# A change to a kernel

A Trainium2 kernel in Tile for eight cores. Each change is traced through the code before it is run; then its result is given, and at the end why.

## The inputs

From the reference program:

~~~python
D_MODEL = 1024
BATCH = 1
SEQ = 1024
DEPTH = 1
DN_HEAD_DIM = 128
DN_WIDTH = D_MODEL // 2
DN_HEADS = DN_WIDTH // DN_HEAD_DIM
SHORT_CONV = 4
GLA_VAL_DIM = 128
GLA_WIDTH = D_MODEL - DN_WIDTH
GLA_HEADS = GLA_WIDTH // GLA_VAL_DIM
GLA_KEY_DIM = GLA_VAL_DIM // 2
GLA_GATE_RANK = 16
GLA_TAU = 16.0
MIX_WIDTH = DN_WIDTH + GLA_WIDTH
IN_SPLITS = (DN_WIDTH, DN_WIDTH, DN_WIDTH, DN_WIDTH, DN_HEADS, DN_HEADS,
             GLA_HEADS * GLA_KEY_DIM, GLA_HEADS * GLA_KEY_DIM, GLA_WIDTH, GLA_WIDTH, GLA_GATE_RANK)
IN_WIDTH = sum(IN_SPLITS)
CHUNK = 64
D_FF = 2816
FFN_CONV = 3
ALPHA = (2.0 * DEPTH) ** 0.25
BETA_INIT = (8.0 * DEPTH) ** -0.25
EPS = 1e-6
kernel_name = "hybrid_deltanet_gla_convffn_deepnorm_adaln"
_first_inputs = setup_float32
_narrow_inputs = setup_float32
~~~

The reference program's inputs, by name, type and shape, before any split over the cores:

~~~text
x: bfloat16 [1, 1024, 1024]
c: bfloat16 [1, 1024]
ln0_g: bfloat16 [1024]
ln0_b: bfloat16 [1024]
w_ada: bfloat16 [1, 1024, 6144]
b_ada: bfloat16 [1, 6144]
w_in: bfloat16 [1, 1024, 3608]
dn_conv: bfloat16 [1, 4, 1536]
dn_a_log: bfloat16 [1, 4]
dn_dt_bias: bfloat16 [1, 4]
dn_norm_g: bfloat16 [1, 128]
gla_w_gate2: bfloat16 [1, 16, 256]
gla_b_gate: bfloat16 [1, 256]
gla_norm_g: bfloat16 [1, 128]
w_o: bfloat16 [1, 1024, 1024]
ln1_g: bfloat16 [1, 1024]
ln1_b: bfloat16 [1, 1024]
ffn_w_up: bfloat16 [1, 1024, 5632]
ffn_conv: bfloat16 [1, 3, 5632]
ffn_conv_b: bfloat16 [1, 5632]
ffn_w_down: bfloat16 [1, 2816, 1024]
ln2_g: bfloat16 [1, 1024]
ln2_b: bfloat16 [1, 1024]
~~~

## The kernel

This version passes the check below. Parts that the changes do not touch are left out, as marked.

~~~python
import numpy as np
import ml_dtypes
import concourse.bass as bass
from concourse import mybir
from concourse.libnrt import PhysicalAddress, get_dma_mask_from_physical, logical_to_physical_core_id
BF = mybir.dt.bfloat16
F32 = mybir.dt.float32
AF = mybir.ActivationFunctionType
ALU = mybir.AluOpType
AX = mybir.AxisListType
GROUPS = [list(range(8))]
ALPHA = 2.0 ** 0.25
EPS = 1e-6
NFF = 22
def input_shard_spec():
    r8 = ("core_a", "core_b", "hbm")
    hd = ("core_b", "hbm")
    return {
        "c": (None, r8),
        "w_ada": (None, r8, None),
        "dn_a_log": (None, hd),
        "gla_w_gate2": (None, None, hd),
        "gla_b_gate": (None, hd),
    }
LIMIT = 206 * 1024
LIFE = {
    "cf": (0, 1), "sumB": (4, 4), "xxx": (0, 0), "st": (0, 0), "mv": (0, 0), "hst": (0, 0), "lnv": (0, 0), "rs": (0, 0), "th": (0, 0), "sumA": (0, 0), "t8": (0, 0), "hTh": (0, 1), "rhs2": (0, 2), "brow": (0, 1), "yd": (0, 1), "spd": (0, 1), "junk2": (4, 4), "tb": (4, 5), "sso": (4, 4), "ft": (4, 4), "ftl": (4, 4), "st2": (7, 7), "y2": (7, 7),  "id0": (0, 9), "dum": (0, 0), "acs": (0, 0), "cb": (0, 7), "wupA": (0, 6), "wupB": (1, 6), "wdn": (5, 7), "wo": (4, 5),
    "r0T": (0, 5), "zg": (3, 4), "g2b": (0, 9), "b2b": (0, 9), "gtb": (0, 9),
    "wada": (0, 3), "xs": (0, 0), "xh": (0, 0), "xn": (0, 0), "xnh": (0, 0), "xr": (0, 4), "hT": (0, 3),
    "v1": (0, 0), "v2": (0, 0), "v3": (0, 4), "wqkv": (0, 1), "wgqk": (0, 3), "wzvg": (0, 3), "wgt": (0, 0),
    "ng": (0, 3), "diag": (0, 3), "gT": (0, 1), "ya": (0, 0), "sp": (0, 1), "laU": (0, 1), "dec": (0, 1),
    "dinc": (0, 3), "dstr": (0, 2), "E1": (0, 1), "E2": (0, 3), "E3": (0, 3), "E4": (0, 3), "pre": (0, 3),
    "KT": (1, 3), "QT": (1, 3), "K": (1, 3), "Q": (1, 3), "V": (1, 3), "vg": (0, 4), "sz": (0, 1),
    "qdm": (0, 3), "qd": (0, 4), "qg": (0, 4), "kdm": (0, 3), "gkT": (0, 3), "gkd": (0, 3), "gat": (0, 4),
    "Sx": (1, 4), "gS": (1, 3), "gSb": (1, 4), "sq": (1, 2), "sqT": (1, 2), "szv": (0, 3), "ez": (3, 3), "orow": (3, 4), "dfT": (3, 4), "gSin": (2, 4), "rxg": (2, 4), "kd": (1, 3), "vk": (1, 3), "deG": (1, 3),
    "N": (2, 2), "att": (2, 4), "SP": (3, 4), "rx": (3, 4), "Sin": (2, 4), "junk": (4, 4), "oz": (4, 4),
    "send": (4, 4), "recv": (2, 5), "oT": (4, 5), "dgt": (0, 0),
    "vv": (5, 5), "ony": (5, 5), "mean": (5, 5), "msq": (5, 5), "var": (5, 5), "rstd": (5, 5), "xc": (5, 5), "xt": (5, 6),
    "h1": (5, 6), "x1T": (5, 7), "act": (6, 7), "x1": (7, 7), "y2": (7, 7), "fin": (7, 8), "allo": (6, 8),
    "X4": (2, 3), "u": (3, 4), "nw": (3, 3), "AT": (3, 3), "QeT": (3, 4), "QPT": (3, 4),
}
def _consts():
    i = np.arange(128)
    r, c = i[:, None], i[None, :]
    up = (r <= c).astype(np.float32)
    gt = (r > c).astype(np.float32)
    one = np.ones((128, 128), np.float32)
    mid = np.broadcast_to((r <= 63), (128, 128)).astype(np.float32)
    f32 = np.concatenate(
        [up, gt, one, -(up - mid) / 16.0, -up / 16.0, -gt / 16.0], axis=1
    ).astype(np.float32)
    ident = np.eye(128, dtype=np.float32)
    def bd(k):
        return ((r // k) == (c // k)).astype(np.float32)
    masks = [ident, up, (r < c).astype(np.float32), bd(8)]
    for k in (8, 16, 32, 64):
        masks.append(-(bd(2 * k) - bd(k)) * up)
    b16 = np.concatenate(masks, axis=1).astype(ml_dtypes.bfloat16)
    fl = np.zeros((8, 128, 2), np.float32)
    for p in range(8):
        fl[p, :, 0] = 1.0 if p >= 4 else 0.0
        fl[p, :, 1] = 1.0 if p > 0 else 0.0
    return f32, b16, fl
def _route(arm, src, dst):
    base = arm.logical - arm.logical % 8
    a, b = (logical_to_physical_core_id(base + r, arm.pa.node_id) for r in (src, dst))
    p = PhysicalAddress.from_phys(b)
    return p.pnc, arm.pa.rid, get_dma_mask_from_physical(a, b)
def kernel(tc, ins, outs):
    nc = tc.nc
# ... lines 71 to 74 left out
    fl_d = nc.inline_tensor(flnp, name="cflag")
    pid = nc.partition_id()
    s = pid // 4
    h = pid % 4
    x = ins["x"][0]
    w_in = ins["w_in"][0].rearrange("(k p) n -> p k n", p=128)
    with tc.sbuf_pool(name="pers", bufs=1) as P, tc.psum_pool(name="ps", bufs=4) as PP:
        placed = []
        def ps(dt=F32, tag="mm"):
            return PP.tile([128, 2048 // (4 if dt == F32 else 2)], dt, name=tag, tag=tag)
        def pf(dt=F32):
            return ps(dt, "fl")
        def sb(name, shape, dt=BF, life=None):
            b, d = life or LIFE.get(name, (0, 9))
            n = 1
            for v_ in shape[1:]:
                n *= v_
            n = -(-n * (4 if dt == F32 else 2) // 64) * 64
            off = 0
            for o_, sz_, b_, d_ in sorted(placed):
                if b <= d_ and b_ <= d and off + n > o_ and o_ + sz_ > off:
                    off = o_ + sz_
            assert off + n <= LIMIT, (name, off, n, sorted(placed))
            placed.append((off, n, b, d))
            return P.tile(shape, dt, name=name, offset=off)
# ... lines 100 to 103 left out
        U, LG, ONE = cf[:, 0:128], cf[:, 128:256], cf[:, 256:384]
        UMU = cf[:, 384:640]
# ... lines 106 to 109 left out
        epst = sb("epst", [128, 1], F32)
        wupA = sb("wupA", [128, 4, 5632])
        wupB = sb("wupB", [128, 4, 5632])
        wdn = sb("wdn", [128, NFF, 1024])
        wo = sb("wo", [128, 8, 1024])
        r0T = sb("r0T", [128, 8, 160])
        zg = sb("zg", [128, 4, 2, 128])
# ... lines 117 to 121 left out
        def after(inst, others):
            inst = getattr(inst, "ins", inst)
            for o_ in others:
                tc.add_manual_dep(inst, getattr(o_, "ins", o_).name, mybir.DependencyInfo(mybir.DependencyClass.NoSync, mybir.DependencyReason.DATA), reason="table order")
        def table(name, others):
            after(nc.scalar.preload_act_table_set(name), others)
        exps, silus = [], []
        table("natural_log_exp_and_others", [])
        wada = sb("wadaA", [128, 2048], life=(0, 0))
        wadaB = sb("wada", [128, 4096])
        ccol = sb("ccol", [128, 1])
        xs = sb("xs", [128, 4, 1024])
        xh = sb("xh", [5, 1024])
        v1 = sb("v1", [64, 128])
        v1b = sb("v1b", [108, 128], life=(0, 0))
        v2 = sb("v2", [88, 128])
        v3 = sb("v3", [44, 128])
        wqkv = sb("wqkv", [128, 3, 8, 128])
        wgqk = sb("wgqk", [128, 8, 128])
        wzvg = sb("wzvg", [128, 8, 384])
        wgt = sb("wgt", [128, 8, 24])
# ... lines 143 to 146 left out
        ng = sb("ng", [128, 2, 128])
        q1, q2 = nc.sync, nc.scalar
        def rows(name):
            return ins[name].rearrange("o (j p) -> (o j) p", p=128) if len(ins[name].shape) == 2 else ins[name].rearrange("(j p) -> j p", p=128)
        nc.gpsimd.memset(halfm[:], -0.5)
# ... lines 152 to 166 left out
        q1.dma_start(out=xh[0:3, :], in_=x[509:512, :])
        q1.dma_start(out=xh[3:5, :], in_=x[bass.ds((pid * 128 + 1022) % 1024, 2), :])
        for c in range(2):
            q1.dma_start(out=xs[:, c, :], in_=x[bass.ds(s * 512 + c * 128, 128), :])
        q1.dma_start(out=wada[:, 0:2048], in_=ins["w_ada"][0][:, 0:2048])
# ... lines 172 to 176 left out
        q2.dma_start(out=ident, in_=id_d[:, :])
        def warm(n, src=None):
            pt = pf()
            for _ in range(n):
                nc.tensor.matmul(pt[:], dum[:, 0:128], dum[:] if src is None else src, start=True, stop=True)
# ... lines 182 to 186 left out
        with tc.manual_schedule(engines={mybir.EngineType.PE, mybir.EngineType.DVE, mybir.EngineType.Activation}):
# ... lines 188 to 193 left out
            xn = sb("xn", [128, 4, 1024])
            xnh = sb("xnh", [5, 1024])
# ... lines 196 to 200 left out
            lnv = sb("lnv", [128, 4], F32)
            def act_stats(src, n, mean, ssq, sm):
                nc.scalar.activation(acs[0:n, :], src, AF.Identity, accum_out=sm)
                nc.scalar.activation(mean, sm, AF.Copy, scale=-1.0 / 1024)
                nc.scalar.activation(acs[0:n, :], src, AF.Square, bias=mean, accum_out=ssq)
# ... lines 206 to 208 left out
            nc.gpsimd.tensor_scalar(xnh[:], xh[:], hst[:, 0:1], hst[:, 4:5], op0=ALU.add, op1=ALU.mult)
            def ada(j0, j1, name, gate, gate2=None):
                n = j1 - j0
                pt = ps()
                for j in range(j0, j1):
                    nc.tensor.matmul(pt[:, j - j0:j - j0 + 1], (wada if j < 16 else wadaB)[:, (j % 16 if j < 16 else j - 16) * 128:(j % 16 if j < 16 else j - 16) * 128 + 128], cond[:], start=True, stop=True)
                mine = sb("mine" + name, [128, n], F32, life=(0, 5))
                every = sb("every" + name, [128, 8, n], F32, life=(0, 5))
                nc.vector.tensor_copy(mine[:], pt[:, 0:n])
                if gate2 is not None:
                    nc.vector.tensor_copy(gate2, mine[:, 0:1])
                with tc.collective(replica_groups=GROUPS, shared_outs=[every[:]], sems=1) as cc:
                    cc.remote_dma_broadcast_einops(every[:], mine[:], remote_sem=cc.sems[0], repeat="R p f -> S p R f")
                    if gate is not None:
                        nc.gpsimd.tensor_copy(gate, mine[:, 0:1])
                    cc.wait_inc(cc.sems[0], 16, acquire=[every[:]])
                return every
            for c in range(2):
# ... lines 227 to 260 left out
            for c in range(2):
                nc.vector.tensor_scalar(xn[:, c, :], xs[:, c, :], mv[:, c, 0:1], rs[:, c:c + 1], op0=ALU.subtract, op1=ALU.mult)
            act_stats(xs[:, 3, :], 128, mv[:, 3, 0:1], mv[:, 3, 1:2], lnv[:, 3:4])
            nc.scalar.activation(lnv[:, 2:3], mv[:, 2, 1:2], AF.Ln, bias=epst[:])
            nc.scalar.activation(rs[:, 2:3], lnv[:, 2:3], AF.Exp, scale=-0.5)
            nc.vector.tensor_scalar(xn[:, 2, :], xs[:, 2, :], mv[:, 2, 0:1], rs[:, 2:3], op0=ALU.subtract, op1=ALU.mult)
            nc.scalar.activation(lnv[:, 3:4], mv[:, 3, 1:2], AF.Ln, scale=1.0 / 1024, bias=epst[:])
            nc.scalar.activation(rs[:, 3:4], lnv[:, 3:4], AF.Exp, scale=-0.5)
            ptk = [ps(BF) for _ in range(4)]
            pwm = pf()
            def trn(c):
                for k in range(8):
                    nc.tensor.transpose(ptk[k // 2][:, (k % 2) * 512 + c * 128:(k % 2) * 512 + (c + 1) * 128], xn[:, c, k * 128:(k + 1) * 128], ident)
            trn(0)
            trn(1)
            for _ in range(2):
                nc.tensor.matmul(pwm[:], dum[:, 0:128], xn[:, 1, 0:512], start=True, stop=True)
            trn(2)
            nc.vector.tensor_scalar(xn[:, 3, :], xs[:, 3, :], mv[:, 3, 0:1], rs[:, 3:4], op0=ALU.add, op1=ALU.mult)
            trn(3)
            pcv2 = pf(BF)
            nc.tensor.transpose(pcv2[:, 0:108], v1b[:], ident[0:108, 0:108])
            nc.tensor.transpose(pcv2[:, 128:216], v2[:], ident[0:88, 0:88])
            pth = pf(BF)
            pth3 = pth[:, 0:64].rearrange("p (k f) -> p k f", f=8)
            for k in range(8):
                nc.tensor.transpose(pth3[:, k, 0:5], xnh[:, k * 128:(k + 1) * 128], ident[0:5, 0:5])
            sumA = sb("sumA", [128, 16], F32)
            nc.vector.tensor_reduce(sumA[:], evA[:].rearrange("p r j -> p j r"), axis=AX.X, op=ALU.add)
# ... lines 290 to 299 left out
            nc.vector.tensor_copy(cv1[:, 64:124], pcv2[:, 0:60])
            hT = sb("hT", [128, 8, 512])
            hTh = sb("hTh", [128, 8, 4])
            def bc8(ap, n):
                return ap.unsqueeze(2).to_broadcast((128, 8, n))
            for k in range(8):
                if k in (0, 3, 6):
                    nc.scalar.activation(hT[:, k, :], ptk[k // 2][:, (k % 2) * 512:(k % 2) * 512 + 512], AF.Identity, bias=B1[:, k:k + 1], scale=S1[:, k:k + 1])
                else:
                    nc.vector.tensor_scalar(hT[:, k, :], ptk[k // 2][:, (k % 2) * 512:(k % 2) * 512 + 512], S1[:, k:k + 1], B1[:, k:k + 1], op0=ALU.mult, op1=ALU.add)
            xhT = sb("xhT", [128, 8, 5], F32)
            nc.vector.tensor_copy(xhT[:], pth3[:, :, 0:5])
            th = sb("th", [128, 8, 3], F32)
            nc.vector.tensor_tensor(th[:], xhT[:, :, 0:3], bc8(S1[:], 3), op=ALU.mult)
            nc.vector.tensor_tensor(hTh[:, :, 0:3], th[:], bc8(B1[:], 3), op=ALU.add)
        def f4(t):
            return t.rearrange("p c f -> p (c f)")
        def bc4(m, n=128):
            return m.unsqueeze(1).to_broadcast((m.shape[0], 4, n))
        gT = sb("gT", [25, 512], F32)
        rhs2 = sb("rhs2", [25, 72], F32)
        nc.gpsimd.memset(gT[:], 1.0)
        brow = sb("brow", [1, 72], F32)
        nc.gpsimd.memset(rhs2[:], 0.0)
        nc.gpsimd.memset(brow[:], 0.0)
        nc.gpsimd.tensor_scalar(rhs2[0:16, 0:64], wg2[:], -1.0, None, op0=ALU.mult)
        nc.gpsimd.tensor_copy(rhs2[0:24, 64:68], ident[0:24, 16:20])
        nc.gpsimd.tensor_scalar(rhs2[0:24, 68:72], ident[0:24, 20:24], -1.0, None, op0=ALU.mult)
        nc.gpsimd.tensor_scalar(brow[:, 0:64], gb[:], -1.0, None, op0=ALU.mult)
        nc.gpsimd.tensor_copy(brow[:, 64:68], dtb[:])
        nc.gpsimd.dma_start(out=rhs2[24:25, :], in_=brow[:])
        diag = sb("diag", [128, 12, 128])
        for i in (1, 0, 2):
            for j in range(4):
                nc.gpsimd.tensor_scalar(diag[:, 3 * j + i, :], ident, cv2[:, 88 + 3 * j + i:89 + 3 * j + i], None, op0=ALU.mult)
        xr = sb("xr", [128, 1024])
        nc.gpsimd.tensor_copy(xr[:], xn[:, bass.ds(h, 1), :].rearrange("p o f -> p (o f)"))
        pre = sb("pre", [128, 3, 516])
        def proj(i):
            pt = pf()
            for k in range(8):
                nc.tensor.matmul(pt[:], wqkv[:, i, k, :], hT[:, k, :], start=k == 0, stop=k == 7)
            if i:
                nc.vector.tensor_copy(pre[:, i, 4:516], pt[:])
            else:
                nc.scalar.copy(pre[:, i, 4:516], pt[:])
        vg = sb("vg", [128, 4, 128])
        sz = sb("szv", [128, 4, 256])
        def zvg(c):
            pt = pf()
            for k in range(8):
                nc.tensor.matmul(pt[:, 0:384], hT[:, k, c * 128:(c + 1) * 128], wzvg[:, k, :], start=k == 0, stop=k == 7)
            nc.vector.tensor_copy(vg[:, c, :], pt[:, 256:384])
            silus.append(nc.scalar.activation(sz[:, c, :], pt[:, 0:256], AF.Silu))
        KT = sb("KT", [128, 512])
        QT = sb("QT", [128, 512])
        K = sb("K", [128, 4, 128])
        Q = sb("Q", [128, 4, 128])
        V = sb("V", [128, 4, 128])
        def convT(i, dT):
            pt = pf()
            for j in range(4):
                nc.tensor.matmul(pt[:], diag[:, 3 * j + i, :], pre[:, i, 1 + j:513 + j], start=j == 0, stop=j == 3)
            silus.append(nc.scalar.activation(dT[:], pt[:], AF.Silu))
        def convR(i, dR):
            pt = pf()
            for c in range(4):
                for j in range(4):
                    nc.tensor.matmul(pt[:, c * 128:(c + 1) * 128], pre[:, i, 1 + j + 128 * c:129 + j + 128 * c], diag[:, 3 * j + i, :], start=j == 0, stop=j == 3)
            silus.append(nc.scalar.activation(f4(dR[:]), pt[:], AF.Silu))
        def rowsT(src, dR, E):
            pt = pf(BF)
            for c in range(4):
                nc.tensor.transpose(pt[:, c * 128:(c + 1) * 128], src[:, c * 128:(c + 1) * 128], ident)
            E(f4(dR[:]), pt[:, 0:512])
        ssn = sb("ssn", [128, 2, 4], F32)
        rn = sb("rn", [128, 2, 4], F32)
        ri = sb("ri", [128, 4], F32)
        cs = sb("cs", [128, 4], F32)
        onb = sb("onb", [128, 1])
        nc.gpsimd.memset(onb[:], 1.0)
        sqT = sb("sqT", [128, 2, 512])
        with tc.manual_schedule(engines={mybir.EngineType.PE}):
            pg = ps()
            for k in range(8):
                nc.tensor.matmul(pg[0:24, :], wgt[:, k, :], hT[:, k, :], start=k == 0, stop=k == 7)
            nc.scalar.copy(gT[0:24, :], pg[0:24, :])
            proj(1)
            pyd = ps()
            pyd4 = pyd[:, 0:32].rearrange("p (c f) -> p c f", f=8)
            for c in range(4):
                nc.tensor.matmul(pyd4[:, c, :], gT[:, c * 128:(c + 1) * 128], rhs2[:, 64:72], start=True, stop=True)
            yd = sb("yd", [128, 32], F32)
            spd = sb("spd", [128, 4, 8], F32)
            nea = sb("nea", [128, 1], F32)
            exps.append(nc.scalar.activation(nea[:], alog[:], AF.Exp))
            nc.scalar.activation(yd[:], pyd[:, 0:32], AF.Abs)
            nc.scalar.activation(yd[:], yd[:], AF.Exp, scale=-1.0)
            nc.scalar.activation(yd[:], yd[:], AF.Ln, bias=1.0)
            nc.vector.scalar_tensor_tensor(f4(spd[:]), pyd[:, 0:32], 0.0, yd[:], op0=ALU.max, op1=ALU.add)
# ... lines 400 to 402 left out
            nc.vector.tensor_scalar(la[:], spd[:, :, bass.ds(h, 1)].rearrange("p c o -> p (c o)"), nea[:], -1.0, op0=ALU.mult, op1=ALU.mult)
            laU = sb("laU", [128, 4, 128], F32)
            for c in range(0, 4, 2):
                nc.vector.tensor_tensor(laU[:, c:c + 2], U.unsqueeze(1).to_broadcast((128, 2, 128)), la[:, c:c + 2].unsqueeze(2).to_broadcast((128, 2, 128)), op=ALU.mult)
            nc.vector.tensor_copy(lb[:], spd[:, :, bass.ds(h + 4, 1)].rearrange("p c o -> p (c o)"))
            phh = pf()
            for i in range(3):
                for k in range(8):
                    nc.tensor.matmul(phh[:, i * 8:i * 8 + 3], wqkv[:, i, k, :], hTh[:, k, 0:3], start=k == 0, stop=k == 7)
            nc.vector.tensor_scalar(pre[:, :, 1:4], phh[:, 0:24].rearrange("p (i f) -> p i f", f=8)[:, :, 0:3], flag[:, 0:1], None, op0=ALU.mult)
            py = pf()
            py4 = py[:, 0:256].rearrange("p (c f) -> p c f", f=64)
            for c in range(4):
                nc.tensor.matmul(py4[:, c, :], gT[:, c * 128:(c + 1) * 128], rhs2[:, 0:64], start=True, stop=True)
            ya = sb("ya", [128, 256], F32, life=(0, 1))
            sp = sb("sp", [128, 4, 64], F32, life=(0, 1))
            nc.scalar.activation(ya[:], py[:, 0:256], AF.Abs)
            nc.scalar.activation(ya[:], ya[:], AF.Exp, scale=-1.0)
            nc.scalar.activation(ya[:], ya[:], AF.Ln, bias=1.0)
            nc.vector.scalar_tensor_tensor(f4(sp[:]), py[:, 0:256], 0.0, ya[:], op0=ALU.max, op1=ALU.add)
            proj(0)
            eG = sb("eG", [128, 12], F32)
            pd = ps()
            for c in range(4):
                nc.tensor.matmul(pd[:, c * 128:(c + 1) * 128], LG, laU[:, c, :], start=True, stop=True)
            pe = ps()
            nc.tensor.matmul(pe[:, 0:4], U, la[:], start=True, stop=True)
            nc.tensor.matmul(pe[:, 4:8], LG, la[:], start=True, stop=True)
            nc.tensor.matmul(pe[:, 8:12], ONE, la[:], start=True, stop=True)
            dec = sb("dec", [128, 4, 128])
            dinc = sb("dinc", [128, 4, 128])
            dstr = sb("dstr", [128, 4, 128])
            exps.append(nc.scalar.activation(f4(dec[:]), pd[:], AF.Exp))
            exps.append(nc.scalar.activation(beta[:], lb[:], AF.Exp, scale=-1.0))
            exps.append(nc.scalar.activation(eG[:], pe[:, 0:12], AF.Exp))
            nc.vector.tensor_tensor(dstr[:], dec[:], bc4(m_str), op=ALU.mult)
            E13 = sb("E1", [64, 4, 2, 128], F32, life=(0, 3))
            E2 = sb("E2", [64, 4, 128], F32)
            E4 = sb("E4", [128, 4, 64], F32)
# ... lines 442 to 467 left out
            N = sb("N", [128, 4, 128])
            att = sb("att", [128, 4, 128])
# ... lines 470 to 475 left out
        nc.vector.tensor_scalar(ssn[:, 1, :], pss[:, 4:8], EPS, None, op0=ALU.add)
        def nt(name):
            return sb(name, [128, 4, 128], life=LIFE.get(name, (2, 2)))
        ib = bc4(ident)
        ib2 = ident.unsqueeze(1).to_broadcast((128, 2, 128))
        T = {n: nt(n) for n in ("Nd", "NdT", "INdT", "N2", "A2", "N2T", "A4", "WT", "X0", "XT0", "Z0", "X1", "XT1", "X4")}
# ... lines 482 to 485 left out
        kd = sb("kd", [128, 4, 128])
        vk = sb("vk", [128, 4, 256])
        deG = sb("deG", [128, 4, 128])
# ... lines 489 to 492 left out
        rk, rq = rn[:, 0, :], rn[:, 1, :]
# ... lines 494 to 498 left out
        nc.gpsimd.tensor_tensor(ri[:], ssn[:, 0, :], rk, op=ALU.mult)
        def mm(g, lhs, rhs, eye=False):
            pt = ps()
            for i in range(2):
                c = 2 * g + i
                o_ = pt[:, i * 128:(i + 1) * 128]
                if eye:
                    nc.tensor.matmul(o_, ident, ident, start=True, stop=False)
                nc.tensor.matmul(o_, lhs[:, c, :], rhs[:, c, :], start=not eye, stop=True)
            return pt[:, 0:256].rearrange("p (c f) -> p c f", f=128)
        def inv(g):
            sl = slice(2 * g, 2 * g + 2)
            A, D = nc.scalar.copy, nc.vector.tensor_copy
            E, F = (A, D) if g == 0 else (D, A)
# ... lines 513 to 526 left out
            yield
            p4 = mm(g, T["N2T"], T["N2"], True)
            pw = mm(g, T["A2"], T["INdT"])
            E(T["A4"][:, sl], p4)
            F(T["WT"][:, sl], pw)
            yield
# ... lines 533 to 537 left out
            for i in range(4):
# ... lines 539 to 546 left out
                yield
        qdm = sb("qdm", [64, 4, 128])
        qd = sb("qd", [64, 4, 128])
        qg = sb("qg", [64, 4, 128])
        kdm = sb("kdm", [64, 4, 128])
        gkT = sb("gkT", [64, 512])
        gkd = sb("gkd", [128, 4, 64])
        gat = sb("gat", [128, 4, 128])
        nc.gpsimd.memset(gat[:], 0.0)
        Sx = sb("Sx", [128, 256])
        nc.gpsimd.memset(Sx[:], 0.0)
        gS = sb("gS", [64, 4, 128], F32)
        gSb = sb("gSb", [64, 4, 128])
        def filler():
            pq = pf()
            for k in range(8):
                nc.tensor.matmul(pq[:], wgqk[:, k, :], hT[:, k, :], start=k == 0, stop=k == 7)
                if k % 2:
                    yield
            nc.vector.scalar_tensor_tensor(qdm[:], pq[0:64, :].rearrange("p (c f) -> p c f", f=128), 0.125, E1, op0=ALU.mult, op1=ALU.mult)
            nc.vector.scalar_tensor_tensor(qd[:], pq[0:64, :].rearrange("p (c f) -> p c f", f=128), 0.125, E3, op0=ALU.mult, op1=ALU.mult)
            nc.scalar.copy(gkT[:], pq[64:128, :])
            nc.vector.tensor_tensor(f4(kdm[:]), gkT[:], f4(E2[:]), op=ALU.mult)
            pt = pf(BF)
            for cc_ in range(4):
                nc.tensor.transpose(pt[:, cc_ * 64:(cc_ + 1) * 64], gkT[:, cc_ * 128:(cc_ + 1) * 128], ident[0:64, 0:64])
            nc.vector.tensor_tensor(f4(gkd[:]), pt[:, 0:256], f4(E4[:]), op=ALU.mult)
            yield
        def run(gens):
            while gens:
                for g in list(gens):
                    try:
                        next(g)
                    except StopIteration:
                        gens.remove(g)
        run([inv(0), inv(1)])
        rowsT(KT, K, nc.scalar.copy)
        proj(2)
        convR(2, V)
        evB = ada(16, 48, "B", wupA[:, 0, 0:1])
        wup_d = ins["ffn_w_up"][0].rearrange("(k p) n -> p k n", p=128)
        wdn_d = ins["ffn_w_down"][0].rearrange("(k p) n -> p k n", p=128)
        for k in range(4):
            q1.dma_start(out=wupA[:, k, :], in_=wup_d[:, k, :])
        nc.gpsimd.tensor_tensor(br[:], beta[:], rk, op=ALU.mult)
        nc.gpsimd.tensor_tensor(rkl[:], rk, eG[:, 4:8], op=ALU.mult)
        nc.gpsimd.tensor_scalar(nbr[:], br[:], -1.0, None, op0=ALU.mult)
        nc.gpsimd.tensor_scalar(rqs[:], rq, 128.0 ** -0.5, None, op0=ALU.mult)
        for c in range(4):
            nc.gpsimd.tensor_scalar(vk[:, c, 128:256], K[:, c, :], eG[:, c:c + 1], None, op0=ALU.mult)
            nc.gpsimd.tensor_scalar(vk[:, c, 0:128], V[:, c, :], ri[:, c:c + 1], None, op0=ALU.mult)
            nc.gpsimd.tensor_scalar(kd[:, c, :], K[:, c, :], rkl[:, c:c + 1], None, op0=ALU.mult)
        for k in range(4):
            q1.dma_start(out=wupB[:, k, :], in_=wup_d[:, 4 + k, :])
        X = T["X4"]
        u = nt("u")
        nw = nt("nw")
        AT = nt("AT")
        QeT = nt("QeT")
        pu = []
        for c in range(4):
            pt = ps()
            nc.tensor.matmul(pt[:, 0:256], X[:, c, :], vk[:, c, :], start=True, stop=True)
            nc.scalar.activation(nw[:, c, :], pt[:, 128:256], AF.Identity, scale=nbr[:, c:c + 1])
            nc.vector.tensor_scalar(u[:, c, :], pt[:, 0:128], br[:, c:c + 1], None, op0=ALU.mult)
            nc.gpsimd.tensor_scalar(deG[:, c, :], ident, eG[:, c:c + 1], None, op0=ALU.mult)
        for c in range(4):
            pt = ps()
            nc.tensor.matmul(pt[:, 0:128], nw[:, c, :], kd[:, c, :], start=True, stop=True)
            nc.vector.scalar_tensor_tensor(AT[:, c, :], ident, eG[:, 8 + c:9 + c], pt[:, 0:128], op0=ALU.mult, op1=ALU.add)
        SP = sb("SP", [128, 3, 256])
        for c in range(4):
            pt = ps()
            nc.tensor.matmul(pt[:, 0:128], kd[:, c, :], u[:, c, :], start=True, stop=c == 0)
            if c == 0:
                nc.tensor.matmul(pt[:, 128:256], AT[:, 0, :], ident, start=True, stop=True)
            elif c < 3:
                nc.tensor.matmul(pt[:, 0:128], AT[:, c, :], SP[:, c - 1, 0:128], start=False, stop=True)
                nc.tensor.matmul(pt[:, 128:256], AT[:, c, :], SP[:, c - 1, 128:256], start=True, stop=True)
            else:
                nc.tensor.matmul(pt[:, 0:128], AT[:, c, :], SP[:, c - 1, 0:128], start=False, stop=True)
            if c < 3:
                nc.vector.tensor_copy(SP[:, c, :], pt[:, 0:256])
            else:
                nc.vector.tensor_copy(Sx[:, 0:128], pt[:, 0:128])
        rowsT(QT, Q, nc.scalar.copy)
        run([filler()])
        for c in range(4):
            zvg(c)
        table("natural_log_exp_and_others", silus)
        for c in range(4):
            if c:
                nc.gpsimd.tensor_tensor(Pg[:, c:c + 1], Pg[:, c - 1:c], E3[:, c - 1, 127:128], op=ALU.mult)
            else:
                nc.gpsimd.memset(Pg[:, 0:1], 1.0)
        pga = pf()
        p4 = pga[:].rearrange("p (c f) -> p c f", f=128)
        for c in range(4):
            nc.tensor.matmul(p4[0:64, c, :], kdm[:, c, 0:64], qdm[:, c, :], start=True, stop=True)
            nc.tensor.matmul(p4[64:128, c, 64:128], kdm[:, c, 64:128], qdm[:, c, 64:128], start=True, stop=True)
        pgs = pf()
        for c in range(4):
            nc.tensor.matmul(pgs[0:64, c * 128:(c + 1) * 128], gkd[:, c, :], vg[:, c, :], start=True, stop=True)
        nc.scalar.copy(gS[:, 0, :], pgs[0:64, 0:128])
        nc.scalar.copy(gSb[:, 0, :], pgs[0:64, 0:128])
        for c in range(1, 4):
            nc.vector.scalar_tensor_tensor(gS[:, c, :], gS[:, c - 1, :], E3[:, c, 127:128], pgs[0:64, c * 128:(c + 1) * 128], op0=ALU.mult, op1=ALU.add)
            if c < 3:
                nc.scalar.copy(gSb[:, c, :], gS[:, c, :])
            else:
                nc.scalar.copy(Sx[0:64, 128:256], gS[:, c, :])
        pkq = pf()
        for c in range(4):
            cc_ = slice(c * 128, (c + 1) * 128)
            nc.tensor.matmul(pkq[:, cc_], KT[:, cc_], QT[:, cc_], start=True, stop=True)
        for c in range(4):
            nc.scalar.activation(att[:, c, :], pkq[:, c * 128:(c + 1) * 128], AF.Identity, scale=rk[:, c:c + 1])
        g0a, b0a = sb("g0a", [128, 8], F32), sb("b0a", [128, 8], F32)
        nc.vector.tensor_scalar(g0a[:], g0, ALPHA, None, op0=ALU.mult)
        nc.vector.tensor_scalar(b0a[:], b0, ALPHA, None, op0=ALU.mult)
        pt = pf(BF)
        for k in range(8):
            nc.tensor.transpose(pt[:, k * 128:(k + 1) * 128], xr[:, k * 128:(k + 1) * 128], ident)
        for k in range(8):
            nc.scalar.activation(r0T[:, k, 0:128], pt[:, k * 128:(k + 1) * 128], AF.Identity, scale=g0a[:, k:k + 1], bias=b0a[:, k:k + 1])
        tr = sb("tr", [128, 8, 2], F32)
        nc.vector.tensor_tensor(tr[:], xhT[:, :, 3:5], bc8(g0a[:], 2), op=ALU.mult)
        nc.vector.tensor_tensor(r0T[:, :, 128:130], tr[:], bc8(b0a[:], 2), op=ALU.add)
        Sin = sb("Sin", [128, 256])
        nc.gpsimd.memset(Sin[:], 0.0)
        with tc.collective(replica_groups=GROUPS, shared_outs=[Sin[:]], sems=1, alternate_barrier_sems=True) as cc:
            for arm in tc.SwitchCoreId([mybir.EngineType.Pool], n=512):
                me = arm.logical % 8
                if me < 4:
                    pnc, rid, mask = _route(arm, me, me + 4)
                    cc.remote_dma(Sin[:], Sx[:], remote_sem=cc.sems[0], pid=pnc, routing_id=rid, dma_engine_mask=mask)
                else:
                    cc.wait_entry_barrier(synchronizes=[Sin[:]])
                    cc.wait_inc(cc.sems[0], bin(_route(arm, me - 4, me)[2]).count("1"), acquire=[Sin[:]])
        nc.gpsimd.tensor_copy(wo[:, 0, 0:1], Sx[:, 0:1])
        q1.dma_start(out=wo[:], in_=ins["w_o"][0].rearrange("(k p) n -> p k n", p=128))
        nc.vector.tensor_tensor(att[:], att[:], dinc[:], op=ALU.mult)
        for c in range(4):
            pt = ps()
            nc.tensor.matmul(pt[:, 0:128], Q[:, c, :], deG[:, c, :], start=True, stop=False)
            nc.tensor.matmul(pt[:, 0:128], nw[:, c, :], att[:, c, :], start=False, stop=True)
            (nc.scalar.copy if c % 2 else nc.vector.tensor_copy)(QeT[:, c, :], pt[:, 0:128])
        nc.vector.tensor_tensor(gat[0:64], p4[0:64], m_inc[0:64].unsqueeze(1).to_broadcast((64, 4, 128)), op=ALU.mult)
        nc.vector.tensor_tensor(gat[64:128, :, 64:128], p4[64:128, :, 64:128], m_inc[64:128, 64:128].unsqueeze(1).to_broadcast((64, 4, 64)), op=ALU.mult)
        nc.gpsimd.tensor_tensor(zg[:].rearrange("p c a f -> p c (a f)"), sz[:], ng[:].rearrange("p a f -> p (a f)").unsqueeze(1).to_broadcast((128, 4, 256)), op=ALU.mult)
        QPT = nt("QPT")
        for c in range(1, 4):
            pt = pf()
            nc.tensor.matmul(pt[:, 0:128], SP[:, c - 1, 128:256], QeT[:, c, :], start=True, stop=True)
            nc.scalar.copy(QPT[:, c, :], pt[:, 0:128])
        for c in range(4):
            nc.scalar.activation(qg[:, c, :], qd[:, c, :], AF.Identity, scale=Pg[:, c:c + 1])
        sumB = sb("sumB", [128, 32], F32)
        nc.vector.tensor_reduce(sumB[:], evB[:].rearrange("p r j -> p j r"), axis=AX.X, op=ALU.add)
        nc.vector.tensor_tensor(modB[:], sumB[:], b_adaT[:, 16:48], op=ALU.add)
        gt1, gtf1 = sb("gt1", [128, 8], F32), sb("gtf1", [128, 8], F32)
        S2, B2 = sb("S2", [128, 8], F32), sb("B2", [128, 8], F32)
        tb = sb("tb", [128, 8], F32)
        nc.vector.tensor_scalar(gt1[:], modB[:, 0:8], 1.0, None, op0=ALU.add)
        nc.vector.tensor_scalar(gtf1[:], modB[:, 24:32], 1.0, None, op0=ALU.add)
        gtb = sb("gtb", [128, 1024], life=(4, 7))
        dgt = sb("dgt", [128, 8, 128], life=(4, 5))
        for k in range(8):
            nc.gpsimd.tensor_scalar(dgt[:, k, :], ident, gtf1[:, k:k + 1], None, op0=ALU.mult)
# ... lines 716 to 721 left out
        oz = sb("oz", [128, 4, 256])
        dfT = sb("dfT", [128, 2, 4, 128])
        po = [pf() for _ in range(4)]
        for c in range(4):
            d, g = po[c][:, 0:128], po[c][:, 128:256]
            nc.tensor.matmul(d, att[:, c, :], u[:, c, :], start=True, stop=False)
            if c > 0:
                nc.tensor.matmul(d, QeT[:, c, :], SP[:, c - 1, 0:128], start=False, stop=False)
            nc.tensor.matmul(g, gat[:, c, :], vg[:, c, :], start=False, stop=False)
            if c > 0:
                nc.tensor.matmul(g, qd[:, c, :], gSb[:, c - 1, :], start=False, stop=False)
        for c in range(4):
            d, g = po[c][:, 0:128], po[c][:, 128:256]
            nc.tensor.matmul(d, (QPT if c else QeT)[:, c, :], Sin[:, 0:128], start=False, stop=False)
            nc.tensor.matmul(g, qg[:, c, :], Sin[0:64, 128:256], start=False, stop=True)
            nc.vector.tensor_tensor(oz[:, c, :], po[c][:, 0:256], zg[:, c].rearrange("p a f -> p (a f)"), op=ALU.mult)
            nc.scalar.activation(junk[:, 0, :], d, AF.Square, scale=rqs[:, c:c + 1], accum_out=sso[:, c, 0:1])
            if c % 2:
                nc.scalar.activation(junk[:, 1, :], g, AF.Square, accum_out=sso[:, c, 1:2])
            else:
                nc.vector.bn_stats(bst[:, c // 2, :], g)
                nc.vector.bn_aggr(bmv[:, c // 2, :], bst[:, c // 2, :])
        nc.vector.tensor_tensor(bmv[:, :, 0], bmv[:, :, 0], bmv[:, :, 0], op=ALU.mult)
        nc.vector.tensor_tensor(bmv[:, :, 0], bmv[:, :, 0], bmv[:, :, 1], op=ALU.add)
        nc.vector.tensor_scalar(sso[:, 0:4:2, 1], bmv[:, :, 0], 128.0, None, op0=ALU.mult)
        nc.scalar.activation(f4(ftl[:]), f4(sso[:]), AF.Ln, scale=1.0 / 128, bias=epst[:])
        nc.scalar.activation(f4(ft[:]), f4(ftl[:]), AF.Exp, scale=-0.5)
        nc.vector.tensor_tensor(ft[:, :, 0], ft[:, :, 0], rqs[:], op=ALU.mult)
        for c in range(4):
            nc.vector.tensor_scalar(dfT[:, 0, c, :], ident, ft[:, c, 0:1], None, op0=ALU.mult)
        for c in range(4):
            if c < 3:
                nc.scalar.activation(dfT[:, 1, c, :], ident, AF.Identity, scale=ft[:, c, 1:2])
            else:
                nc.gpsimd.tensor_scalar(dfT[:, 1, c, :], ident, ft[:, c, 1:2], None, op0=ALU.mult)
        pt = ps()
        for _ in range(6):
# ... lines 759 to 763 left out
        for j in range(2):
            pt = ps()
            for c in range(4):
                nc.tensor.matmul(pt[:, c * 128:(c + 1) * 128], oz[:, c, j * 128:(j + 1) * 128], dfT[:, j, c, :], start=True, stop=True)
            src = pt[:].rearrange("p (c f) -> p c f", f=128)
            E = nc.vector.tensor_copy if j else nc.scalar.copy
            E(send[:, :, j, 0:128], src)
            E(send[:, 1:4, j, 128:130], src[:, 0:3, 126:128])
            E(hal[:, j, 0:2], src[:, 3, 126:128])
        with tc.collective(replica_groups=GROUPS, shared_outs=[recv[:]], sems=2, alternate_barrier_sems=True) as cc:
            for arm in tc.SwitchCoreId([mybir.EngineType.Pool], n=512):
                me = arm.logical % 8
# ... lines 776 to 785 left out
                src_ = [b_ + r for r in range(4)] + ([0, 1, 2, 3] if me == 4 else [])
                cc.wait_inc(cc.sems[0], 2 * sum(bin(_route(arm, r, me)[2]).count("1") for r in src_), acquire=[recv[:]])
                cc.wait_inc(cc.sems[1], loc, acquire_for_writing=[send[:], hal[:]], block_collective=True)
        nc.gpsimd.tensor_copy(wdn[:, 0, 0:1], recv[:, 0, 0, 0:1])
        for k in range(0, NFF, 2):
# ... lines 791 to 804 left out
        pt = pf()
# ... lines 806 to 860 left out
        ring = {}
        def wk(nm):
            if nm not in ring:
                ring[nm] = [[sb("%s%d" % (nm, i_), [128, 128], life=(6, 6)) for i_ in range(4)], 0]
            lst = ring[nm]
            lst[1] += 1
            return lst[0][lst[1] % 4]
        act = sb("act", [128, NFF, 128])
        allo = sb("allo", [128, 8, 1024])
        fsil = []
        def conv(o_, j, dst):
            t0 = wk("t0")
            t1 = wk("t1")
            nc.scalar.activation(t0[:], o_[:, 2:130], AF.Identity, scale=cv3[:, j:j + 1], bias=fcb[:, j:j + 1])
            nc.vector.scalar_tensor_tensor(t1[:], o_[:, 1:129], cv2[:, 44 + j:45 + j], t0[:], op0=ALU.mult, op1=ALU.add)
            nc.vector.scalar_tensor_tensor(dst, o_[:, 0:128], cv2[:, j:j + 1], t1[:], op0=ALU.mult, op1=ALU.add)
# ... lines 877 to 893 left out
        pt = ps(BF)
# ... lines 895 to 899 left out
        q1.dma_start(out=g2b[:], in_=ins["ln2_g"][:, :].to_broadcast((128, 1024)))
        q1.dma_start(out=b2b[:], in_=ins["ln2_b"][:, :].to_broadcast((128, 1024)))
# ... lines 902 to 934 left out
        with tc.collective(replica_groups=GROUPS, shared_outs=[allo[:]], sems=3) as cc:
            for arm in tc.SwitchCoreId([mybir.EngineType.Pool], n=512):
# ... lines 937 to 940 left out
                if me == 0:
                    n = sum(bin(_route(arm, r, 0)[2]).count("1") for r in range(8))
                    for i, (a, b) in enumerate(cuts):
                        cc.wait_inc(cc.sems[i], n, acquire=[allo[:, :, a:b]])
        o3 = outs[0][0].rearrange("(r p) f -> p r f", p=128)
        for i, (a, b) in enumerate(cuts):
            (nc.sync if i % 2 else nc.scalar).dma_start(out=o3[:, :, a:b], in_=allo[:, :, a:b])
~~~

## The check

Each version is built for the chip and then run in the instruction-level simulator with its race detector on. The run must end, and the outputs must be finite and agree with the reference within bounds. A version can fail by a data race, a semaphore race, a deadlock, NaN or inf, wrong values, a read of memory that it has not written, or a refusal by the build. The simulator fills memory that was never written with NaN and refuses most reads of bytes that still belong to an earlier tile. Tile gives a tile its slot at its first write; tiles of one tag take their slots in the order in which the code first writes them, while other ready work may be reordered; a deadlock over slots is found when the kernel is built. The race detector takes semaphore waits and drains, with what follows from them, as order. Queue order serves between TensorE's matmuls and transposes, except in the row-tile case below; on another engine it does not order a compute instruction's write after an earlier compute instruction's read, whatever the distance. It also counts as data races, when nothing orders them, two engines on one PSUM bank and 32-partition quadrant, reads included; two matmuls from different row tiles of one tiling mode into one bank and quadrant; and two Pool instructions in which different Q7 cores both read or both write the same 16 partitions, the cores being counted from each operand's start partition. A wait on an engine's compute instruction covers its earlier compute instructions. Most reads of SBUF or PSUM bytes last written under another tensor's name are refused, padding included.

## Change 1, to the kernel above

~~~diff
--- before.py
+++ after.py
@@ -26,18 +26,18 @@
 LIFE = {
     "cf": (0, 1), "sumB": (4, 4), "xxx": (0, 0), "st": (0, 0), "mv": (0, 0), "hst": (0, 0), "lnv": (0, 0), "rs": (0, 0), "th": (0, 0), "sumA": (0, 0), "t8": (0, 0), "hTh": (0, 1), "rhs2": (0, 2), "brow": (0, 1), "yd": (0, 1), "spd": (0, 1), "junk2": (4, 4), "tb": (4, 5), "sso": (4, 4), "ft": (4, 4), "ftl": (4, 4), "st2": (7, 7), "y2": (7, 7),  "id0": (0, 9), "dum": (0, 0), "acs": (0, 0), "cb": (0, 7), "wupA": (0, 6), "wupB": (1, 6), "wdn": (5, 7), "wo": (4, 5),
     "r0T": (0, 5), "zg": (3, 4), "g2b": (0, 9), "b2b": (0, 9), "gtb": (0, 9),
-    "wada": (0, 3), "xs": (0, 0), "xh": (0, 0), "xn": (0, 0), "xnh": (0, 0), "xr": (0, 4), "hT": (0, 3),
-    "v1": (0, 0), "v2": (0, 0), "v3": (0, 4), "wqkv": (0, 1), "wgqk": (0, 3), "wzvg": (0, 3), "wgt": (0, 0),
-    "ng": (0, 3), "diag": (0, 3), "gT": (0, 1), "ya": (0, 0), "sp": (0, 1), "laU": (0, 1), "dec": (0, 1),
-    "dinc": (0, 3), "dstr": (0, 2), "E1": (0, 1), "E2": (0, 3), "E3": (0, 3), "E4": (0, 3), "pre": (0, 3),
-    "KT": (1, 3), "QT": (1, 3), "K": (1, 3), "Q": (1, 3), "V": (1, 3), "vg": (0, 4), "sz": (0, 1),
-    "qdm": (0, 3), "qd": (0, 4), "qg": (0, 4), "kdm": (0, 3), "gkT": (0, 3), "gkd": (0, 3), "gat": (0, 4),
-    "Sx": (1, 4), "gS": (1, 3), "gSb": (1, 4), "sq": (1, 2), "sqT": (1, 2), "szv": (0, 3), "ez": (3, 3), "orow": (3, 4), "dfT": (3, 4), "gSin": (2, 4), "rxg": (2, 4), "kd": (1, 3), "vk": (1, 3), "deG": (1, 3),
+    "wada": (0, 3), "xs": (0, 0), "xh": (0, 0), "xn": (0, 0), "xnh": (0, 0), "xr": (0, 4), "hT": (0, 4),
+    "v1": (0, 0), "v2": (0, 0), "v3": (0, 4), "wqkv": (0, 1), "wgqk": (0, 3), "wzvg": (0, 4), "wgt": (0, 0),
+    "ng": (0, 4), "diag": (0, 3), "gT": (0, 1), "ya": (0, 0), "sp": (0, 1), "laU": (0, 1), "dec": (0, 1),
+    "dinc": (0, 4), "dstr": (0, 2), "E1": (0, 1), "E2": (0, 3), "E3": (0, 3), "E4": (0, 3), "pre": (0, 3),
+    "KT": (1, 4), "QT": (1, 4), "K": (1, 3), "Q": (1, 4), "V": (1, 3), "vg": (0, 4), "sz": (0, 1),
+    "qdm": (0, 4), "qd": (0, 4), "qg": (0, 4), "kdm": (0, 4), "gkT": (0, 3), "gkd": (0, 3), "gat": (0, 4),
+    "Sx": (1, 4), "gS": (1, 3), "gSb": (1, 4), "sq": (1, 2), "sqT": (1, 2), "szv": (3, 4), "ez": (3, 3), "orow": (3, 4), "dfT": (3, 4), "gSin": (2, 4), "rxg": (2, 4), "kd": (1, 3), "vk": (1, 3), "deG": (1, 4),
     "N": (2, 2), "att": (2, 4), "SP": (3, 4), "rx": (3, 4), "Sin": (2, 4), "junk": (4, 4), "oz": (4, 4),
     "send": (4, 4), "recv": (2, 5), "oT": (4, 5), "dgt": (0, 0),
     "vv": (5, 5), "ony": (5, 5), "mean": (5, 5), "msq": (5, 5), "var": (5, 5), "rstd": (5, 5), "xc": (5, 5), "xt": (5, 6),
     "h1": (5, 6), "x1T": (5, 7), "act": (6, 7), "x1": (7, 7), "y2": (7, 7), "fin": (7, 8), "allo": (6, 8),
-    "X4": (2, 3), "u": (3, 4), "nw": (3, 3), "AT": (3, 3), "QeT": (3, 4), "QPT": (3, 4),
+    "X4": (2, 3), "u": (3, 4), "nw": (3, 4), "AT": (3, 3), "QeT": (3, 4), "QPT": (3, 4),
 }
 def _consts():
     i = np.arange(128)
@@ -345,11 +345,15 @@
                 nc.scalar.copy(pre[:, i, 4:516], pt[:])
         vg = sb("vg", [128, 4, 128])
         sz = sb("szv", [128, 4, 256])
-        def zvg(c):
+        def gv(c):
             pt = pf()
             for k in range(8):
-                nc.tensor.matmul(pt[:, 0:384], hT[:, k, c * 128:(c + 1) * 128], wzvg[:, k, :], start=k == 0, stop=k == 7)
-            nc.vector.tensor_copy(vg[:, c, :], pt[:, 256:384])
+                nc.tensor.matmul(pt[:, 0:128], hT[:, k, c * 128:(c + 1) * 128], wzvg[:, k, 256:384], start=k == 0, stop=k == 7)
+            nc.vector.tensor_copy(vg[:, c, :], pt[:, 0:128])
+        def zg_(c):
+            pt = pf()
+            for k in range(8):
+                nc.tensor.matmul(pt[:, 0:256], hT[:, k, c * 128:(c + 1) * 128], wzvg[:, k, 0:256], start=k == 0, stop=k == 7)
             silus.append(nc.scalar.activation(sz[:, c, :], pt[:, 0:256], AF.Silu))
         KT = sb("KT", [128, 512])
         QT = sb("QT", [128, 512])
@@ -583,10 +587,10 @@
         rowsT(KT, K, nc.scalar.copy)
         proj(2)
         convR(2, V)
-        evB = ada(16, 48, "B", wupA[:, 0, 0:1])
+        evB = ada(16, 48, "B", None)
         wup_d = ins["ffn_w_up"][0].rearrange("(k p) n -> p k n", p=128)
         wdn_d = ins["ffn_w_down"][0].rearrange("(k p) n -> p k n", p=128)
-        for k in range(4):
+        for k in range(1, 4):
             q1.dma_start(out=wupA[:, k, :], in_=wup_d[:, k, :])
         nc.gpsimd.tensor_tensor(br[:], beta[:], rk, op=ALU.mult)
         nc.gpsimd.tensor_tensor(rkl[:], rk, eG[:, 4:8], op=ALU.mult)
@@ -632,18 +636,12 @@
         rowsT(QT, Q, nc.scalar.copy)
         run([filler()])
         for c in range(4):
-            zvg(c)
-        table("natural_log_exp_and_others", silus)
+            gv(c)
         for c in range(4):
             if c:
                 nc.gpsimd.tensor_tensor(Pg[:, c:c + 1], Pg[:, c - 1:c], E3[:, c - 1, 127:128], op=ALU.mult)
             else:
                 nc.gpsimd.memset(Pg[:, 0:1], 1.0)
-        pga = pf()
-        p4 = pga[:].rearrange("p (c f) -> p c f", f=128)
-        for c in range(4):
-            nc.tensor.matmul(p4[0:64, c, :], kdm[:, c, 0:64], qdm[:, c, :], start=True, stop=True)
-            nc.tensor.matmul(p4[64:128, c, 64:128], kdm[:, c, 64:128], qdm[:, c, 64:128], start=True, stop=True)
         pgs = pf()
         for c in range(4):
             nc.tensor.matmul(pgs[0:64, c * 128:(c + 1) * 128], gkd[:, c, :], vg[:, c, :], start=True, stop=True)
@@ -655,12 +653,32 @@
                 nc.scalar.copy(gSb[:, c, :], gS[:, c, :])
             else:
                 nc.scalar.copy(Sx[0:64, 128:256], gS[:, c, :])
+        Sin = sb("Sin", [128, 256])
+        nc.gpsimd.memset(Sin[:], 0.0)
+        with tc.collective(replica_groups=GROUPS, shared_outs=[Sin[:]], sems=1, alternate_barrier_sems=True) as cc:
+            for arm in tc.SwitchCoreId([mybir.EngineType.Pool], n=512):
+                me = arm.logical % 8
+                if me < 4:
+                    pnc, rid, mask = _route(arm, me, me + 4)
+                    cc.remote_dma(Sin[:], Sx[:], remote_sem=cc.sems[0], pid=pnc, routing_id=rid, dma_engine_mask=mask)
+                else:
+                    cc.wait_entry_barrier(synchronizes=[Sin[:]])
+                    cc.wait_inc(cc.sems[0], bin(_route(arm, me - 4, me)[2]).count("1"), acquire=[Sin[:]])
+        nc.gpsimd.tensor_copy(wupA[:, 0, 0:1], Sx[:, 0:1])
+        nc.gpsimd.tensor_copy(wo[:, 0, 0:1], Sx[:, 0:1])
+        q1.dma_start(out=wupA[:, 0, :], in_=wup_d[:, 0, :])
+        q1.dma_start(out=wo[:], in_=ins["w_o"][0].rearrange("(k p) n -> p k n", p=128))
         pkq = pf()
         for c in range(4):
             cc_ = slice(c * 128, (c + 1) * 128)
             nc.tensor.matmul(pkq[:, cc_], KT[:, cc_], QT[:, cc_], start=True, stop=True)
         for c in range(4):
-            nc.scalar.activation(att[:, c, :], pkq[:, c * 128:(c + 1) * 128], AF.Identity, scale=rk[:, c:c + 1])
+            nc.vector.scalar_tensor_tensor(att[:, c, :], pkq[:, c * 128:(c + 1) * 128], rk[:, c:c + 1], dinc[:, c, :], op0=ALU.mult, op1=ALU.mult)
+        pga = pf()
+        p4 = pga[:].rearrange("p (c f) -> p c f", f=128)
+        for c in range(4):
+            nc.tensor.matmul(p4[0:64, c, :], kdm[:, c, 0:64], qdm[:, c, :], start=True, stop=True)
+            nc.tensor.matmul(p4[64:128, c, 64:128], kdm[:, c, 64:128], qdm[:, c, 64:128], start=True, stop=True)
         g0a, b0a = sb("g0a", [128, 8], F32), sb("b0a", [128, 8], F32)
         nc.vector.tensor_scalar(g0a[:], g0, ALPHA, None, op0=ALU.mult)
         nc.vector.tensor_scalar(b0a[:], b0, ALPHA, None, op0=ALU.mult)
@@ -672,20 +690,9 @@
         tr = sb("tr", [128, 8, 2], F32)
         nc.vector.tensor_tensor(tr[:], xhT[:, :, 3:5], bc8(g0a[:], 2), op=ALU.mult)
         nc.vector.tensor_tensor(r0T[:, :, 128:130], tr[:], bc8(b0a[:], 2), op=ALU.add)
-        Sin = sb("Sin", [128, 256])
-        nc.gpsimd.memset(Sin[:], 0.0)
-        with tc.collective(replica_groups=GROUPS, shared_outs=[Sin[:]], sems=1, alternate_barrier_sems=True) as cc:
-            for arm in tc.SwitchCoreId([mybir.EngineType.Pool], n=512):
-                me = arm.logical % 8
-                if me < 4:
-                    pnc, rid, mask = _route(arm, me, me + 4)
-                    cc.remote_dma(Sin[:], Sx[:], remote_sem=cc.sems[0], pid=pnc, routing_id=rid, dma_engine_mask=mask)
-                else:
-                    cc.wait_entry_barrier(synchronizes=[Sin[:]])
-                    cc.wait_inc(cc.sems[0], bin(_route(arm, me - 4, me)[2]).count("1"), acquire=[Sin[:]])
-        nc.gpsimd.tensor_copy(wo[:, 0, 0:1], Sx[:, 0:1])
-        q1.dma_start(out=wo[:], in_=ins["w_o"][0].rearrange("(k p) n -> p k n", p=128))
-        nc.vector.tensor_tensor(att[:], att[:], dinc[:], op=ALU.mult)
+        for c in range(4):
+            zg_(c)
+        table("natural_log_exp_and_others", silus)
         for c in range(4):
             pt = ps()
             nc.tensor.matmul(pt[:, 0:128], Q[:, c, :], deG[:, c, :], start=True, stop=False)
~~~

### Trace

**Step 1. The hunks.**
- LIFE: hT, wzvg, ng, dinc, KT, QT, Q, qdm, kdm, deG and nw now end at 4; szv moves from (0, 3) to (3, 4).
- `zvg` splits into `gv` (128 columns to vg) and `zg_` (256 columns to sz); each takes one "fl" tile.
- `ada(16, 48, "B", None)` loses its gate copy into wupA; the wupA loop now starts at 1.
- The pre-collective loop calls `gv`; the table call and pga leave that place.
- The Sin collective, the wo gate copy and the wo load move up to follow Sx. A gate copy and load for `wupA[:, 0, :]` join them.
- att becomes one DVE `scalar_tensor_tensor`; pga follows pkq.
- `zg_` and the table call replace the old Sin block; the separate dinc multiply goes.

**Step 2. The moved first write of wo.** `sb` lets two tiles share bytes only if their lives are disjoint. wo is (4, 5), so its 16 KiB may lie over any tile ending at 3 or earlier. Its first write, `nc.gpsimd.tensor_copy(wo[:, 0, 0:1], Sx[:, 0:1])`, now comes before pkq, pga, `zg_`, the QeT loop and the zg product. Does any later read touch a tile that ends at 3?

Taking the later reads in order:
- pkq reads KT (4), QT (4). att reads rk (in rn, default 0..9) and dinc (4).
- pga reads kdm (4), qdm (4). The transposes read xr (4); r0T ends at 5 and xhT has the default life.
- `zg_` reads hT (4), wzvg (4) and writes sz (4).
- QeT reads Q (4), deG (4), nw (4), att (4). gat is (0, 4).
- zg reads sz (4), ng (4). QPT reads SP (4), QeT (4). qg reads qd (4) and Pg.
- po reads u, vg, gSb, gat, all ending at 4, and Sin (4).

The tiles still ending at 3 are read earlier, among them gkd in pgs; gS and E3 in the gS loop; kd, vk, AT and X4 in the u, AT and SP loops; wgqk, gkT and E4 in `filler`. Each reader precedes the wo write in the code. The eleven extended lives match the moved reads.

**Step 3. szv at (3, 4).** Can sz lie over a tile still in use when first written? It may share bytes with tiles ending at 2 or earlier: dstr (0, 2), sqT (1, 2), the inversion tiles (2, 2). Its only printed writer is now `silus.append(nc.scalar.activation(sz[:, c, :], ...))` in `zg_`, well after `run([inv(0), inv(1)])`. All four c trips write all 256 columns before the gpsimd product reads `sz[:]`. The bytes are written under that name before their read.

**Step 4. Space.** Life 4 gains hT 8192, wzvg 6144, ng 512, and 1024 each for dinc, KT, QT, Q, qdm, kdm, deG and nw: 23040 bytes, while sz (2048) leaves lives 0 to 2 and enters 4. The large life-4 tiles are wupA 45056, wupB 45056 and wo 16384, or 106496 of 210944. wdn (45056) does not live at 4, so its region can hold ordinary life-4 tiles. The printed small life-4 tiles add roughly 30 KiB plus the 25 KiB here. Several `sb` calls are left out, so the total cannot be formed; first-fit fragmentation remains a modest risk, with no printed line showing an overrun.

**Step 5. The "fl" slots.** The pool has four bufs per tag. The new order is gv0..gv3, pgs, pkq, pga, the transposes' pt, zg_0..zg_3, three QPT tiles, four po tiles. pga is held until the two gat multiplies, written in the code after `zg_` and the QeT loop. Does zg_2 wait for pga while gat waits for zg_2?

With strict rotation, pgs, pkq, pga, pt would be slots 0 to 3 and zg_2 would take pga's slot. Even so, gat needs only pga's matmuls, m_inc and gat's memset; nothing in it depends on `zg_`. No manual schedule encloses this region: the printed PE block ended before `ssn[:, 1, :]`. DVE work that is ready may therefore be reordered ahead. Slots also come from a free pool, so zg_0 to zg_3 can cycle through the other three, released by the pgs, pkq and pt readers and then by each Silu. po needs all four slots, and the gat lines precede it. No cycle forms.

**Step 6. att.** `scalar_tensor_tensor(att[:, c, :], pkq[...], rk[:, c:c + 1], dinc[:, c, :], mult, mult)` has one PSUM tensor input, one SBUF tensor input and one `[128, 1]` F32 scalar. The Trainium skill's PSUM page allows VectorE at most one PSUM tensor input, and that holds. All operands start at partition 0. Output is bf16 to SBUF. The value pkq·rk·dinc equals the old pair of operations with one rounding fewer. The only consumers, QeT and po, come later.

**Step 7. The Sin exchange.** Is Sx complete at the send? DVE writes `Sx[:, 0:128]` at c = 3 of the SP loop and ACT writes `Sx[0:64, 128:256]` at c = 3 of the gS loop; both lie above the collective, and Pool's memset of Sx lies earlier. vg, needed by pgs, comes from `gv`. Every core memsets Sin; receiver cores 4 to 7 then pass `wait_entry_barrier(synchronizes=[Sin[:]])`, then `wait_inc`; in their arms cores 0 to 3 only send. Core 0 goes to 4, core 3 to 7, and the mask count used by the wait is recomputed from the same route. The collective order stays A, B, Sin, recv, allo, so barrier alternation sees the same sequence. Pool inputs to Sx (vk, kd, Pg, deG) precede it, so Pool is not blocked ahead of its own producers.

**Step 8. wupA and the lost gate.** Loads k = 1, 2, 3 now carry no gate; wupA's life (0, 6) shares bytes with nothing before 7, so an early load harms no tile. `wupA[:, 0, 0:1]` is written by Pool, then overwritten in full by `q1.dma_start(out=wupA[:, 0, :], ...)`; Tile tracks that write after write. All four slices are filled. `if gate is not None` accepts None. The gate copies read Sx with the same start partition, so each Q7 core keeps its own 16 partitions.

**Step 9. Table order and split columns.** `gv` uses wzvg columns 256:384 and `zg_` 0:256, matching the old layout. The table call follows all `zg_` Silus and takes `silus` as dependencies. The later Ln needs sso, hence po, whose slots need the `zg_` tiles released, so it cannot overtake the Silus. The Silu table load is in left-out lines and is not judged.

**Step 10. pga and row tiles.** The kdm matmuls contract over 64 partitions into a bank of their own; its earlier tenant was evacuated by another engine before release, and the next waits for the DVE reads. No bank is shared across row tiles by the move.

**Step 11. Weighing.** No printed line yields a fault. The riskiest access is the earlier write of wo over bytes of life-3 tiles, closed by the extended LIFE rows for hT, wzvg, KT, QT, Q, qdm, kdm, dinc, ng, deG and nw. The pga hold is next, closed by gat's independence of `zg_`. The leftover doubt is first-fit space. The forecast is that the version should pass.

Verdict before the run: it passes the check (chance of passing: 77 in 100).

### Result

The version passed the check.

## Why change 1 passed

A near version deadlocked:

~~~text
concourse.bass_interp.DeadlockException: Deadlock detected!
Tile szv_397 (needed by I-1859, InstActivation from kernel.py::357) is waiting for a slot of tag 'offset=139264 bytes=2048 bufs=1 align_bytes=32' of pool 'pers' (bufs=1); live tiles on the bytes of that tag's free slots: wo_117.
Tile fl_1911 (needed by I-1912, InstMatmult from kernel.py::707) is waiting for a slot of tag 'fl' (without tag= or offset=, a tile's tag is its name) of pool 'ps' (bufs=4); all of that tag's slots are held by fl_1850, fl_1860, fl_1870, fl_1880.
[cut]
~~~

From that version to this one:

~~~diff
--- before.py
+++ after.py
@@ -27,16 +27,16 @@
     "cf": (0, 1), "sumB": (4, 4), "xxx": (0, 0), "st": (0, 0), "mv": (0, 0), "hst": (0, 0), "lnv": (0, 0), "rs": (0, 0), "th": (0, 0), "sumA": (0, 0), "t8": (0, 0), "hTh": (0, 1), "rhs2": (0, 2), "brow": (0, 1), "yd": (0, 1), "spd": (0, 1), "junk2": (4, 4), "tb": (4, 5), "sso": (4, 4), "ft": (4, 4), "ftl": (4, 4), "st2": (7, 7), "y2": (7, 7),  "id0": (0, 9), "dum": (0, 0), "acs": (0, 0), "cb": (0, 7), "wupA": (0, 6), "wupB": (1, 6), "wdn": (5, 7), "wo": (4, 5),
     "r0T": (0, 5), "zg": (3, 4), "g2b": (0, 9), "b2b": (0, 9), "gtb": (0, 9),
-    "wada": (0, 3), "xs": (0, 0), "xh": (0, 0), "xn": (0, 0), "xnh": (0, 0), "xr": (0, 4), "hT": (0, 3),
-    "v1": (0, 0), "v2": (0, 0), "v3": (0, 4), "wqkv": (0, 1), "wgqk": (0, 3), "wzvg": (0, 3), "wgt": (0, 0),
-    "ng": (0, 3), "diag": (0, 3), "gT": (0, 1), "ya": (0, 0), "sp": (0, 1), "laU": (0, 1), "dec": (0, 1),
-    "dinc": (0, 3), "dstr": (0, 2), "E1": (0, 1), "E2": (0, 3), "E3": (0, 3), "E4": (0, 3), "pre": (0, 3),
-    "KT": (1, 3), "QT": (1, 3), "K": (1, 3), "Q": (1, 3), "V": (1, 3), "vg": (0, 4), "sz": (0, 1),
-    "qdm": (0, 3), "qd": (0, 4), "qg": (0, 4), "kdm": (0, 3), "gkT": (0, 3), "gkd": (0, 3), "gat": (0, 4),
-    "Sx": (1, 4), "gS": (1, 3), "gSb": (1, 4), "sq": (1, 2), "sqT": (1, 2), "szv": (0, 3), "ez": (3, 3), "orow": (3, 4), "dfT": (3, 4), "gSin": (2, 4), "rxg": (2, 4), "kd": (1, 3), "vk": (1, 3), "deG": (1, 3),
+    "wada": (0, 3), "xs": (0, 0), "xh": (0, 0), "xn": (0, 0), "xnh": (0, 0), "xr": (0, 4), "hT": (0, 4),
+    "v1": (0, 0), "v2": (0, 0), "v3": (0, 4), "wqkv": (0, 1), "wgqk": (0, 3), "wzvg": (0, 4), "wgt": (0, 0),
+    "ng": (0, 4), "diag": (0, 3), "gT": (0, 1), "ya": (0, 0), "sp": (0, 1), "laU": (0, 1), "dec": (0, 1),
+    "dinc": (0, 4), "dstr": (0, 2), "E1": (0, 1), "E2": (0, 3), "E3": (0, 3), "E4": (0, 3), "pre": (0, 3),
+    "KT": (1, 4), "QT": (1, 4), "K": (1, 3), "Q": (1, 4), "V": (1, 3), "vg": (0, 4), "sz": (0, 1),
+    "qdm": (0, 4), "qd": (0, 4), "qg": (0, 4), "kdm": (0, 4), "gkT": (0, 3), "gkd": (0, 3), "gat": (0, 4),
+    "Sx": (1, 4), "gS": (1, 3), "gSb": (1, 4), "sq": (1, 2), "sqT": (1, 2), "szv": (3, 4), "ez": (3, 3), "orow": (3, 4), "dfT": (3, 4), "gSin": (2, 4), "rxg": (2, 4), "kd": (1, 3), "vk": (1, 3), "deG": (1, 4),
     "N": (2, 2), "att": (2, 4), "SP": (3, 4), "rx": (3, 4), "Sin": (2, 4), "junk": (4, 4), "oz": (4, 4),
     "send": (4, 4), "recv": (2, 5), "oT": (4, 5), "dgt": (0, 0),
     "vv": (5, 5), "ony": (5, 5), "mean": (5, 5), "msq": (5, 5), "var": (5, 5), "rstd": (5, 5), "xc": (5, 5), "xt": (5, 6),
     "h1": (5, 6), "x1T": (5, 7), "act": (6, 7), "x1": (7, 7), "y2": (7, 7), "fin": (7, 8), "allo": (6, 8),
-    "X4": (2, 3), "u": (3, 4), "nw": (3, 3), "AT": (3, 3), "QeT": (3, 4), "QPT": (3, 4),
+    "X4": (2, 3), "u": (3, 4), "nw": (3, 4), "AT": (3, 3), "QeT": (3, 4), "QPT": (3, 4),
 }
 def _consts():
~~~

The change moves the first write of `wo`, `nc.gpsimd.tensor_copy(wo[:, 0, 0:1], Sx[:, 0:1])`, ahead of `zg_`, pkq and pga; the QeT loop and the zg product already followed it. In `sb`, two tiles share bytes only when their lives are disjoint, and `wo` is (4, 5). So a tile first written after that copy and needed before `wo` is released must have a life that overlaps 4 to 5, or first fit may give it bytes that `wo` holds.

The near version differs only in `LIFE`. It kept `"szv": (0, 3)`, so first fit could put szv inside `wo`. Its message says so: `szv_397`, needed by I-1859, waits for 2048 bytes at 139264 held by `wo_117`. Counting one tile, eight matmuls and one activation per trip, I-1859 is the Silu of `zg_`'s first trip on `fl_1850`. `fl_1860`, `fl_1870` and `fl_1880` are the next three trips, so all four "fl" slots stay held, and `fl_1911`, likely the first QPT tile, waits too. `wo` cannot be released: its readers (left out) likely need oz, and oz needs zg and sz.

`"szv": (3, 4)` overlaps `wo` in life and forces other bytes. The other eleven extensions do the same for tiles read after the copy; the printed part of the message names none of them. The kernel above passed with Q, deG, nw, dinc and ng ending at 3 and read after the copy, so the run does not show that all eleven were needed. The rule comes from `sb` and the message.

On a chip. No chip run of this version is shown, and a pass in the simulator leaves that open.

The trace in hindsight. The forecast was right. Step 2 decided it, with step 3 for szv: every tile that the printed lines use after the early `wo` write now ends at 4 or later, the eleven extensions recount correctly, and 23040 bytes in step 4 does too.

Step 2 is wrong to say that the eleven lives match "the moved reads": Q, deG, nw and ng are read in lines that did not move and that already followed the `wo` copy.

Step 7 is false in "Pool inputs to Sx (vk, kd, Pg, deG)". Pg feeds only qg and deG only QeT; the Pool products among Sx's inputs include vk, kd, br (through u) and nbr (through nw), and these precede the send, so the conclusion stands.

Step 4's space doubt rested on left-out `sb` calls; the pass settles it. Step 5's doubt about pga is settled too, and the near message agrees: with all four "fl" slots held by `zg_` tiles, pga had already been released. Step 9 left the Silu table load open.

To carry over. When a change moves the first write of a tile placed by hand-written lifetimes to an earlier point, list every tile first written after that point and needed before the moved tile is released, and check that its lifetime overlaps the moved tile's. For a tile only read after that point, check that it can be released without the moved tile.
